# A change to a kernel

A Trainium2 kernel in raw Bass. Each change is traced through the code before it is run; then its result is given, and at the end why.

## The inputs

From the reference program:

~~~python
D_MODEL = 1024
BATCH = 1
SEQ = 512
DEPTH = 1
DEC_BATCH = 8
DEC_SEQ = 4
PAST_LEN = 2048
PAGE_SIZE = 128
H_A = 8
NOPE_DIM = 64
ROPE_DIM = 32
V_DIM = 64
Q_LORA = 768
KV_LORA = 256
MLA_THETA = 10000.0
H_B = 8
HD_B = 64
ROT_B = HD_B // 4
ROPE_THETA = 500000.0
DILATIONS = ((128, 1), (512, 4), (2048, 16))
WIN_MAX = 2048
BAND_BLOCK = 128
Q_BLOCK = 128
D_FF = -(-8 * D_MODEL // (3 * 256)) * 256
PLE_DIM = 256
EPS = 1e-6
NEG_INF = -1e30
B_WIDTH = H_B * HD_B
_A_END = Q_LORA + KV_LORA + ROPE_DIM
SPLIT_POINTS = (Q_LORA, Q_LORA + KV_LORA, _A_END, _A_END + B_WIDTH, _A_END + 2 * B_WIDTH)
IN_WIDTH = _A_END + 3 * B_WIDTH
MIX_WIDTH = H_A * V_DIM + H_B * HD_B
kernel_name = 'hybrid_mla_dilated_swa_decoder_step'
_drawn_inputs = setup_inputs
def setup_inputs(seed: int = 0) -> dict:
    key = jax.random.key(seed)
    keys = list(jax.random.split(key, 40))
    f32 = jnp.float32
    def nrm(shape, scale=1.0):
        return jax.random.normal(keys.pop(), shape, f32) * scale
    def gain(n):
        return 1.0 + 0.05 * jax.random.normal(keys.pop(), (DEPTH, n), f32)
    def dense(i, o):
        return nrm((DEPTH, i, o), i ** -0.5)
    n_pages = PAST_LEN // PAGE_SIZE
    n_used = DEC_BATCH * n_pages
    n_pool = n_used + max(1, n_used // 4)
    win_buf = min(WIN_MAX, PAST_LEN)
    page_table = jax.random.permutation(keys.pop(), n_pool)[:n_used].reshape(DEC_BATCH, n_pages).astype(jnp.int32)
    return {
        'x_prompt': nrm((BATCH, SEQ, D_MODEL)),
        'x_sample': nrm((DEC_BATCH, DEC_SEQ, D_MODEL)),
        'cache_latent': nrm((DEPTH, n_pool, PAGE_SIZE, KV_LORA)),
        'cache_krope': nrm((DEPTH, n_pool, PAGE_SIZE, ROPE_DIM)),
        'cache_swa_k': nrm((DEPTH, DEC_BATCH, win_buf, H_B, HD_B)),
        'cache_swa_v': nrm((DEPTH, DEC_BATCH, win_buf, H_B, HD_B)),
        'page_table': page_table,
        'p_prompt': nrm((DEPTH, BATCH, SEQ, PLE_DIM)),
        'p_sample': nrm((DEPTH, DEC_BATCH, DEC_SEQ, PLE_DIM)),
        'g_attn': gain(D_MODEL),
        'w_in': dense(D_MODEL, IN_WIDTH),
        'g_qa': gain(Q_LORA),
        'w_qb': dense(Q_LORA, H_A * (NOPE_DIM + ROPE_DIM)),
        'g_kva': gain(KV_LORA),
        'w_kvb': dense(KV_LORA, H_A * (NOPE_DIM + V_DIM)),
        'g_qn': gain(NOPE_DIM),
        'g_qr': gain(ROPE_DIM),
        'g_kn': gain(NOPE_DIM),
        'g_kr': gain(ROPE_DIM),
        'g_qs': gain(HD_B),
        'g_ks': gain(HD_B),
        'g_oa': gain(H_A * V_DIM),
        'g_ob': gain(B_WIDTH),
        'w_o': dense(MIX_WIDTH, D_MODEL),
        'g_ffn': gain(D_MODEL),
        'w_gate': dense(D_MODEL, D_FF),
        'w_up': dense(D_MODEL, D_FF),
        'w_down': dense(D_FF, D_MODEL),
        'g_ple': gain(D_MODEL),
        'w_ple_gate': dense(D_MODEL, D_MODEL),
        'b_ple_gate': nrm((DEPTH, D_MODEL), 0.02),
        'w_ple_proj': dense(PLE_DIM, D_MODEL),
    }
def setup_inputs(seed=0):
    import zlib
    import numpy as np
    out = dict(_drawn_inputs(seed))
    spreads = {}
    factors = {'g_qr': 5.034, 'g_kn': 2.971, 'g_ple': 8.0, 'b_ple_gate': 52.78}
    for name, (base, spread) in spreads.items():
        noise = np.random.default_rng([zlib.crc32(name.encode()), seed]).standard_normal(out[name].shape)
        drawn = base * np.exp(spread * noise) if base else spread * noise
        out[name] = __import__('jax').numpy.asarray(drawn.astype(out[name].dtype))
    for name, factor in factors.items():
        out[name] = (out[name] * factor).astype(out[name].dtype)
    return out
~~~

## The kernel

This version passes the check below. Parts that the changes do not touch are left out, as marked.

~~~python
from contextlib import ExitStack
import concourse.bass as bass
from concourse import mybir
F32 = mybir.dt.float32
F32R = mybir.dt.float32r
I32 = mybir.dt.int32
ACT = mybir.ActivationFunctionType
ALU = mybir.AluOpType
AX = mybir.AxisListType
ADD_ALL = bass.bass_isa.ReduceOp.add
MAX_ALL = bass.bass_isa.ReduceOp.max
P = 128
D = 1024
KD = D // P
NP_ = 512
NB, NQ = 8, 4
NS = NB * NQ
T = NP_ + NS
HT = T // 2
H = 8
NOPE, ROPE, HQ = 64, 32, 96
QL, KVL = 768, 256
KQ, KC = QL // P, KVL // P
DFF = 2816
KF = DFF // P
HD = 64
HP = H // 2
PAST, PAGE = 2048, 128
NPG = PAST // PAGE
POOL = 160
PLE = 256
EPS = 1e-6
NEG = -1e30
SC_A = HQ ** -0.5
SC_B = HD ** -0.5
NIN = 21
NU = 17
U_CQ, U_LAT, U_KR, U_QS, U_KS = 0, 6, 8, 9, 13
HALVES = (12, 10)
SLOT = HALVES[0] * P
REC = 512
STR = (PAST - REC) // 16
NKW = 896 + NS
LOOP_LINKS = 9
NT_W = 9
PR = 8
C_ONE, C_B64, C_B96, C_RS, C_RQ, C_ID = (i * P for i in range(6))
C_MA = 6 * P
C_MB = C_MA + 512
C_CS = C_MB + 512
C_SS = C_CS + T
C_CQ = C_SS + T
C_SQ = C_CQ + T
C_MN = C_SQ + T
C_MW = C_MN + NB * 32
C_MX = C_MW + 896
NC_ = C_MX + NB * 32
G_ATT, G_FFN, G_PLE, B_PLE, G_QA, G_KVA, G_Q, G_K, G_QS, G_KS, G_OA, G_OB, G_EPS, NG = (
    0, 8, 16, 24, 32, 38, 40, 41, 42, 43, 44, 48, 52, 53)
W_IN, W_QB = 0, NIN
W_O = W_QB + H
W_GU = W_O + KD
W_DN = W_GU + 2 * HALVES[0]
W_GU2 = W_DN + KD
W_DN2 = W_GU2 + 2 * HALVES[1]
W_PL = W_DN2 + KD
def build(nc, x, cst, gains, win, wqb, wk, wv, wkt, wo, wgu, wdn, wdn2, wpl, plt, pgt, pgk, pgl, ck, cv, pt,
          y, o_lat, o_kr, o_ks, o_vs, o_ck, o_cv):
    with ExitStack() as ctx:
        place = [-(-nc.sbuf_base // 32) * 32]
        def at(name, shape, off, dt=F32):
            return nc.alloc_sbuf_tensor_at(name, shape, dt, offset=off)
        def room(cols):
            off = place[0]
            place[0] = off + -(-cols * 4 // 32) * 32
            assert place[0] <= nc.sbuf_usable_end, place[0]
            return off
        def sb(name, shape, dt=F32):
            n = 1
            for x in shape[1:]:
                n *= x
            return at(name, shape, room(n), dt)
        def sem(name):
            return ctx.enter_context(nc.semaphore(name))
        hT = sb("hT", [P, KD, T])
        o_a, o_b, o_big = room(KD * T), room(KD * T), room(25 * T)
        aT = at("aT", [P, KD, T], o_a)
        aHi = at("aHi", [P, KD, T], o_a, F32R)
        aLo = at("aLo", [P, KD, T], o_b, F32R)
        big = at("big", [P, 25 * T], o_big)
        uT = big[:, 0:NU * T].rearrange("p (t n) -> p t n", n=T)
        QT = big[:, NU * T:].rearrange("p (t n) -> p t n", n=T)
# ... lines 93 to 100 left out
        KT = kv1[:, :].rearrange("p (t n) -> p t n", n=T)
# ... lines 102 to 115 left out
        C = sb("C", [P, NC_])
        G = sb("G", [P, NG])
        wK = sb("wK", [P, KC, 512])
        wV = sb("wV", [P, KC, 512])
        sq = sb("sq", [P, 2, T])
        R = sb("R", [P, 2, T])
        tmp = sb("tmp", [P, 2, T])
        att = at("att", [P, 4, 512], o_split)
        pr = att
        sqK = att[:, 0:2, :]
        sRaw = att[:, 2:4, :].rearrange("p a (t c) -> p (a t) c", c=64)
        S = sq[:, :, :].rearrange("p a n -> p (a n)")[:, 0:544].rearrange("p (t c) -> p t c", c=32)
        E = sq[:, :, :].rearrange("p a n -> p (a n)")[:, 544:1088].rearrange("p (t c) -> p t c", c=32)
# ... lines 129 to 147 left out
        mx = sb("mx", [P, 32])
        mxa = sb("mxa", [P, 32])
        es = sb("es", [P, 32])
        st = sb("st", [P, 16])
        ptab = sb("ptab", [1, NB * NPG], I32)
        ps = [ctx.enter_context(nc.psum_tensor(f"ps{i}", [P, 2, 512], F32)) for i in range(4)]
        s_c, s_c2, s_x, s_g, s_wk, s_wkt, s_plt, s_pt = (sem(n) for n in (
# ... lines 155 to 158 left out
        h_tmp, h_hi, h_lo, pl_hi, pl_lo = (sem(n) for n in ("hid_tmp", "hid_hi", "hid_lo", "plt_hi", "plt_lo"))
        cq_hi, cq_lo = sem("cq_hi"), sem("cq_lo")
        w_used = sem("unit_done")
        n_sq, n_squ, n_rt, n_out, n_rot, n_nc, n_rope = (sem(n) for n in (
            "norm_sq", "norm_summed", "norm_root", "norm_out", "rot_mm", "rope_cos", "rope_out"))
        vs_mm, vs_ev, in_ev, qb_ev, k_mm, k_ev, v_mm, v_ev = (sem(n) for n in (
            "vs_mm", "vs_ev", "in_ev", "qb_ev", "k_mm", "k_ev", "v_mm", "v_ev"))
# ... lines 166 to 186 left out
        out_c, out_s, out_y = sem("copies_out"), sem("states_out"), sem("y_out")
        def cm(off, rows=slice(0, P), n=P):
            return C[rows, off:off + n]
        FULL, LO, MID = slice(0, P), slice(0, HQ), slice(NOPE, HQ)
        groups = []
        def group(tiles, rows, ones, n, gain, w=T, rope=None, split=None):
            groups.append(dict(src=tiles, dst=tiles, rows=rows, ones=ones, n=n, gain=gain, w=w, rope=rope, split=split))
            return len(groups) - 1
        a_split = (aHi, aLo)
        g_x = group([hT[:, k, :] for k in range(KD)], FULL, cm(C_ONE), D, G_ATT, split=a_split)
        g_cq = group([uT[:, k, :] for k in range(KQ)], FULL, cm(C_ONE), QL, G_QA)
        g_lat = group([uT[:, U_LAT + k, :] for k in range(KC)], FULL, cm(C_ONE), KVL, G_KVA)
        g_kr = group([uT[MID, U_KR, :]], MID, C[MID, C_B96 + NOPE:C_B96 + HQ], ROPE, G_K, rope=(C_RQ, C_CQ, C_SQ))
        g_qs = [group([uT[:, U_QS + i, :]], FULL, cm(C_B64), HD, G_QS, rope=(C_RS, C_CS, C_SS)) for i in range(HP)]
        g_ks = [group([uT[:, U_KS + i, :]], FULL, cm(C_B64), HD, G_KS, rope=(C_RS, C_CS, C_SS)) for i in range(HP)]
        g_qh = [group([QT[LO, h, :]], LO, C[LO, C_B96:C_B96 + HQ], None, G_Q, rope=(C_RQ, C_CQ, C_SQ)) for h in range(H)]
        LOW = slice(0, NOPE)
        g_kh = [group([KT[LOW, h, 0:NP_]], LOW, C[LOW, C_B96:C_B96 + NOPE], NOPE, G_K, w=NP_) for h in range(H)]
        g_oa = group([aT[:, k, :] for k in range(HP)], FULL, cm(C_ONE), H * HD, G_OA, split=a_split)
        g_ob = group([aT[:, HP + k, :] for k in range(HP)], FULL, cm(C_ONE), H * HD, G_OB, split=(aHi[:, HP:KD, :], aLo[:, HP:KD, :]))
        g_f = group([hT[:, k, :] for k in range(KD)], FULL, cm(C_ONE), D, G_FFN, split=a_split)
        g_p = group([hT[:, k, :] for k in range(KD)], FULL, cm(C_ONE), D, G_PLE, split=a_split)
        tiles_before = [sum(len(g["src"]) for g in groups[:i]) for i in range(len(groups) + 1)]
        ropes_before = [sum(g["rope"] is not None for g in groups[:i]) for i in range(len(groups) + 1)]
        splits_before = [sum(len(g["src"]) for g in groups[:i] if g["split"]) for i in range(len(groups) + 1)]
        def norm_squares(g):
            q = groups[g]
            rows, w = q["rows"], q["w"]
            for j, src in enumerate(q["src"]):
                k = tiles_before[g] + j
                if k >= 2:
                    nc.scalar.wait_ge(n_squ, k - 1)
                nc.scalar.activation(sq[rows, k % 2, 0:w], src, ACT.Square).then_inc(n_sq, 1)
        def norm_root(g):
            q = groups[g]
            rows, w = q["rows"], q["w"]
            nc.scalar.wait_ge(n_squ, tiles_before[g + 1])
            if g >= 2:
                nc.scalar.wait_ge(n_out, g - 1)
            scale = 1.0 / q["n"] if rows == FULL else 1.0
            nc.scalar.activation(R[rows, g % 2, 0:w].rearrange("p (a n) -> p a n", a=2),
                                 ps[2 + g % 2][rows, :, 0:w // 2], ACT.Sqrt, scale=scale,
                                 bias=G[rows, G_EPS:G_EPS + 1]).then_inc(n_rt, 1)
        def act_hi(g):
            q = groups[g]
            for j in range(len(q["src"])):
                k = splits_before[g] + j
                nc.scalar.wait_ge(n_tmp, k + 1)
                nc.scalar.activation(q["split"][0][:, j, :], tmp[:, k % 2, :], ACT.Copy).then_inc(n_hi, 1)
        def act_norms(gs, between=None):
            norm_squares(gs[0])
            for i, g in enumerate(gs):
                if i + 1 < len(gs):
                    norm_squares(gs[i + 1])
                norm_root(g)
                if between and i == 0:
                    between()
                if groups[g]["split"]:
                    act_hi(g)
        def dve_lo(g, j):
            q = groups[g]
            k = splits_before[g] + j
            nc.vector.wait_ge(n_hi, k + 1)
            nc.vector.tensor_tensor(q["split"][1][:, j, :], tmp[:, k % 2, :], q["split"][0][:, j, :].bitcast(F32),
                                    ALU.subtract).then_inc(n_lo, 1)
        def act_weight(u, width, i=0):
            nc.scalar.wait_ge(w_in_[u % 2], i * 8 + 16 * (u // 2 + 1))
            if u >= 2:
                nc.scalar.wait_ge(w_used, i + (u - 1))
            nc.scalar.activation(wHi[:, u % 2, 0:width], ring[:, u % 2, 0:width], ACT.Copy).then_inc(w_hi, 1)
        def dve_weight(u, width, i=0):
            nc.vector.wait_ge(w_hi, i + (u + 1))
            nc.vector.tensor_tensor(wLo[:, u % 2, 0:width], ring[:, u % 2, 0:width], wHi[:, u % 2, 0:width].bitcast(F32),
                                    ALU.subtract).then_inc(w_lo, 1)
        def pe_norm(g):
            q = groups[g]
            rows, hw = q["rows"], q["w"] // 2
            if g >= 2:
                nc.tensor.wait_ge(n_rt, g - 1)
            for j in range(len(q["src"])):
                k = tiles_before[g] + j
                nc.tensor.wait_ge(n_sq, k + 1)
                for a in range(2):
                    last = nc.tensor.matmul(ps[2 + g % 2][rows, a, 0:hw], q["ones"], sq[rows, k % 2, a * hw:(a + 1) * hw],
                                            start=(j == 0), stop=(j == len(q["src"]) - 1))
                last.then_inc(n_squ, 1)
        def pe_rot(g):
            q = groups[g]
            rows, w, i = q["rows"], q["w"], ropes_before[g]
            nc.tensor.wait_ge(n_out, g + 1)
            if i >= 1:
                nc.tensor.wait_ge(n_rope, i)
            for a in range(2):
                last = nc.tensor.matmul(ps[1][rows, a, 0:HT], C[rows, q["rope"][0] + rows.start:q["rope"][0] + rows.stop],
                                        q["dst"][0][:, a * HT:(a + 1) * HT], start=True, stop=True)
            last.then_inc(n_rot, 1)
        def pe_norms(gs):
            for i, g in enumerate(gs):
                pe_norm(g)
                if i and groups[gs[i - 1]]["rope"]:
                    pe_rot(gs[i - 1])
            if groups[gs[-1]]["rope"]:
                pe_rot(gs[-1])
        def pool_cos(g):
            q = groups[g]
            rows, i = q["rows"], ropes_before[g]
            nc.gpsimd.wait_ge(n_out, g + 1)
            if i >= 1:
                nc.gpsimd.wait_ge(n_rope, i)
            nc.gpsimd.tensor_tensor(tmp[rows, 0, :], q["dst"][0], C[rows, q["rope"][1]:q["rope"][1] + T],
                                    ALU.mult).then_inc(n_nc, 1)
        chain = dict(base=0, n=0)
        def link(ins):
            chain["n"] += 1
            ins.then_inc(dve, 1)
            nc.vector.wait_ge(dve, chain["base"] + chain["n"])
        def dve_scale(g, between=None):
            q = groups[g]
            rows, w = q["rows"], q["w"]
            nc.vector.wait_ge(n_rt, g + 1)
            link(nc.vector.reciprocal(R[rows, g % 2, 0:w], R[rows, g % 2, 0:w]))
            for j, (src, dst) in enumerate(zip(q["src"], q["dst"])):
                gc = q["gain"] + (j if len(q["src"]) > 1 else 0)
                if q["split"]:
                    k = splits_before[g] + j
                    if k >= 2:
                        nc.vector.wait_ge(n_lo, k - 1)
                    nc.vector.scalar_tensor_tensor(out=tmp[:, k % 2, :], in0=src, scalar=G[rows, gc:gc + 1], in1=R[rows, g % 2, 0:w],
                                                   op0=ALU.mult, op1=ALU.mult).then_inc(n_tmp, 1)
                    if j == 1 and between:
                        between()
                    if j >= 1:
                        dve_lo(g, j - 1)
                    continue
                last = nc.vector.scalar_tensor_tensor(out=dst, in0=src, scalar=G[rows, gc:gc + 1], in1=R[rows, g % 2, 0:w],
                                                      op0=ALU.mult, op1=ALU.mult)
            if q["split"]:
                dve_lo(g, len(q["src"]) - 1)
                nc.vector.wait_ge(n_lo, splits_before[g + 1])
                nc.vector.sem_inc(n_out, 1)
            else:
                last.then_inc(n_out, 1)
        def dve_rope(g):
            q = groups[g]
            rows, i = q["rows"], ropes_before[g]
            nc.vector.wait_ge(n_rot, i + 1)
            link(nc.vector.tensor_tensor(tmp[rows, 1, :].rearrange("p (a n) -> p a n", a=2), ps[1][rows, :, 0:HT],
                                         C[rows, q["rope"][2]:q["rope"][2] + T].rearrange("p (a n) -> p a n", a=2),
                                         ALU.mult))
            nc.vector.wait_ge(n_nc, i + 1)
            nc.vector.tensor_tensor(q["dst"][0], tmp[rows, 0, :], tmp[rows, 1, :], ALU.add).then_inc(n_rope, 1)
        def dve_norms(gs):
            for i, g in enumerate(gs):
                dve_scale(g)
                if i and groups[gs[i - 1]]["rope"]:
                    dve_rope(gs[i - 1])
            if groups[gs[-1]]["rope"]:
                dve_rope(gs[-1])
        RUN1 = [g_cq, g_lat, g_kr]
        RUN2 = g_qs + g_ks
        RUN3 = g_qh + g_kh
        def mm3(u, cols, pair, rows, x, i=0, k0=0, nk=KD, kw=P, step=0, parts=None):
            if i is not None:
                nc.tensor.wait_ge(w_lo, i + (u + 1))
            hi, lo = wHi[:, u % 2, :], wLo[:, u % 2, :]
            for k in range(nk):
                if step:
                    nc.tensor.wait_ge(parts or n_lo, step + k)
                c = slice((k0 + k) * kw, (k0 + k) * kw + cols)
                for z, (w, xx) in enumerate(((hi, x[0]), (hi, x[1]), (lo, x[0]))):
                    for a in range(2):
                        ins = nc.tensor.matmul(pair[rows, a, 0:HT], w[:, c], xx[:, k, a * HT:(a + 1) * HT],
                                               start=(k == 0 and z == 0), stop=(k == nk - 1 and z == 2))
            return ins
        def sp_weight(u, src, i=0):
            if u >= 2:
                nc.sync.wait_ge(w_lo, i + (u - 1))
            nc.sync.dma_start(ring[:, u % 2, 0:src.shape[-1]], src).then_inc(w_in_[u % 2], 16)
        def sp_weight_loop(u0, n, src):
            pairs = src.rearrange("(f j) p n -> j f p n", j=2)
            with nc.sync.Fori(0, n // 2) as f:
                for j in range(2):
                    sp_weight(u0 + j, pairs[j, bass.ds(f, 1), :, :].rearrange("a p n -> p (a n)"), f * 2)
        units = [(h, i) for h in range(2 * H) for i in range(4)]
        def heads(h):
            if h < H:
                return QT[LO, h, :], KT[LO, h, :], vA
            r = slice((h % 2) * HD, (h % 2) * HD + HD)
            c = (h - H) // 2
            return uT[r, U_QS + c, :], uT[r, U_KS + c, :], vB
        W_WIDE, QB_WIDE, PL_WIDE = KD * P, KQ * HQ, (KD + 2) * P
        DN_WIDE = tuple(n * P for n in HALVES)
# ... lines 379 to 401 left out
                def load_page_T(t):
                    src = bass.ds(page[t], 1)
                    sp.dma_start(pgT[:, t % PR, :], pgt[src, :, :].rearrange("a p n -> p (a n)")).then_inc(pg_in[t % PR], 16)
                    sp.dma_start(pgR[MID, t % PR, :], pgk[src, :, :].rearrange("a p n -> p (a n)")).then_inc(pg_in[t % PR], 16)
# ... lines 406 to 437 left out
        def _(pool):
            HALF = (PAST - NQ) // 2
            def copy_k(b, z):
                c = slice(2 * z, 2 * z + 2)
                pool.dma_start(o_ck[b, c].rearrange("c p n -> (c p n)").rearrange("(a n) -> a n", a=32),
                               ck[b, c].rearrange("c p n -> (c p n)").rearrange("(a n) -> a n", a=32)).then_inc(out_c, 16)
            def copy_v(b, z):
                pool.dma_start(o_cv[b, z * HALF:(z + 1) * HALF, :],
                               cv[b, NQ + z * HALF:NQ + (z + 1) * HALF, :]).then_inc(out_c, 16)
# ... lines 447 to 488 left out
        def _(act):
# ... lines 490 to 493 left out
            def in_copy(m):
                act.wait_ge(w_used, W_IN + m + 1)
                rows = MID if m == U_KR else FULL
                dst = uT[rows, m, :] if m < NU else QT[:, m - NU, :]
                act.activation(dst.rearrange("p (a n) -> p a n", a=2), ps[m % 2][rows, :, 0:HT], ACT.Copy).then_inc(in_ev, 1)
                act_weight(m + 2, W_WIDE if m + 2 < NIN else QB_WIDE)
            for m in range(U_QS):
                in_copy(m)
            act.wait_ge(in_ev, U_QS)
            act_norms(RUN1)
            for m in range(U_QS, NIN):
                in_copy(m)
            for k in range(KQ):
                act.wait_ge(n_out, g_cq + 1)
                act.activation(aHi[:, k, :], uT[:, k, :], ACT.Copy).then_inc(cq_hi, 1)
            for t in range(5):
                act.wait_ge(vs_mm, t + 1)
                act.activation(vB[:, t, :] if t < 4 else vNew[:, :], ps[1][0:P if t < 4 else NS, t % 2, :], ACT.Copy).then_inc(vs_ev, 1)
            for h in range(H):
                norm_squares(RUN2[h])
                act.wait_ge(w_used, W_QB + h + 1)
                act.activation(QT[LO, h, :].rearrange("p (a n) -> p a n", a=2), ps[0][LO, :, 0:HT], ACT.Copy).then_inc(qb_ev, 1)
                norm_root(RUN2[h])
                act_weight(W_QB + h + 2, QB_WIDE if h + 2 < H else W_WIDE) if h + 2 < H else None
            for h in range(H):
                act.wait_ge(k_mm, h + 1)
                act.activation(KT[LOW, h, 0:NP_], ps[0][LOW, h % 2, :], ACT.Copy).then_inc(k_ev, 1)
            for t in range(4):
                act.wait_ge(v_mm, t + 1)
                act.activation(vA[:, t, :], ps[0][:, t % 2, :], ACT.Copy).then_inc(v_ev, 1)
            act.wait_ge(v_mm, 5)
            act.wait_ge(n_rope, ropes_before[RUN2[-1] + 1])
            act.activation(tmp[0:NS, 0, 0:512], ps[0][0:NS, 0, :], ACT.Square).then_inc(kn_sq, 1)
            act.wait_ge(tn_mm, 1)
            act.activation(latNew[:, :], ps[0][0:NS, 1, 0:KVL], ACT.Copy).then_inc(tn_ev, 1)
            act.wait_ge(k_ev, H)
            act.wait_ge(qb_ev, H)
            act_norms(RUN3)
            act.wait_ge(kn_ss, 1)
            act.activation(rkN[:, :], rkN[:, :], ACT.Sqrt, scale=1.0 / NOPE, bias=G[0:NS, G_EPS:G_EPS + 1]).then_inc(k_rt, 1)
            for n in range(len(units) + 4):
                if n < len(units):
# ... lines 536 to 576 left out
                def gate_up(f, j, nxt):
                    act_weight(w0 + 2 * j + 2, nxt[0], f * 4)
                    act.wait_ge(w_used, f * 4 + (w0 + 2 * j + 2))
                    act.wait_ge(h_tmp, f * 2 + (before + j))
                    act.activation(tmp[:, j, :].rearrange("p (a n) -> p a n", a=2), ps[2 * j][:, :, 0:HT],
                                   ACT.Silu).then_inc(gu_act, 1)
                    act_weight(w0 + 2 * j + 3, nxt[1], f * 4)
                    act.wait_ge(h_tmp, f * 2 + (before + j + 1))
                    dst = hidHi[:, bass.ds(f * 2 + j, 1), :].rearrange("p a n -> p (a n)")
                    act.activation(dst, sq[:, j, :], ACT.Copy).then_inc(h_hi, 1)
# ... lines 587 to 604 left out
            def act_ple(m, j, more):
                act.wait_ge(w_used, m + (W_PL + j + 1))
                act.wait_ge(pl_mul, m + j)
                act.activation(tmp[:, j, :].rearrange("p (a n) -> p a n", a=2), ps[2 * j][:, :, 0:HT],
                               ACT.Sigmoid, bias=G[:, bass.ds(m + (B_PLE + j), 1)]).then_inc(pl_act, 1)
                if more:
                    act_weight(W_PL + j + 2, PL_WIDE, m)
# ... lines 612 to 617 left out
        def _(pe):
# ... lines 619 to 621 left out
            def in_tile(m):
                if m >= 2:
                    pe.wait_ge(in_ev, m - 1)
                cols, rows = (HQ, LO) if m == U_KR else (P, FULL)
                mm3(W_IN + m, cols, ps[m % 2], rows, a_split, step=1 if m == 0 else 0).then_inc(w_used, 1)
            for m in range(U_QS + 2):
                in_tile(m)
            for g in RUN1:
                pe_norm(g)
            for m in range(U_QS + 2, NIN):
                in_tile(m)
            pe.wait_ge(in_ev, NIN)
            for t in range(5):
                n = P if t < 4 else NS
                if t >= 2:
# ... lines 637 to 643 left out
            for h in range(H):
                if h:
                    pe.wait_ge(qb_ev, h)
                mm3(W_QB + h, HQ, ps[0], LO, a_split, nk=KQ, kw=HQ, step=0 if h else 1, parts=cq_lo).then_inc(w_used, 1)
                pe_norm(RUN2[h])
                if h:
                    pe_rot(RUN2[h - 1])
            pe_rot(RUN2[-1])
            pe.wait_ge(s_wk, 32)
            pe.wait_ge(qb_ev, H)
# ... lines 654 to 801 left out
                def gate_up(f, j, step=0):
                    pe.wait_ge(gu_ev[j], f + before // 2)
                    for z in range(2):
                        mm3(w0 + 2 * j + z, P, ps[2 * j + z], FULL, a_split, i=f * 4, step=0 if z else step).then_inc(w_used, 1)
# ... lines 806 to 824 left out
            def ple(m, j, step=0):
                pe.wait_ge(pl_ev[j], m)
                mm3(W_PL + j, P, ps[2 * j], FULL, a_split, i=m * 2, step=step)
                mm3(W_PL + j, P, ps[2 * j + 1], FULL, (plHi, plLo), i=None, k0=KD, nk=2).then_inc(w_used, 1)
            ple(0, 0, splits_before[g_p] + 1)
            ple(0, 1)
# ... lines 831 to 834 left out
        def _(v):
            v.wait_ge(s_x, 16)
            v.wait_ge(s_g, 16)
            v.wait_ge(s_c, 16)
            dve_scale(g_x, lambda: (dve_weight(0, W_WIDE), dve_weight(1, W_WIDE)))
            def in_weight(m):
                dve_weight(m + 2, W_WIDE if m + 2 < NIN else QB_WIDE)
            for m in range(U_QS):
                in_weight(m)
            for g in RUN1:
                dve_scale(g)
            for m in range(U_QS, NIN):
                in_weight(m)
            v.wait_ge(w_used, NIN)
            for k in range(KQ):
                v.wait_ge(cq_hi, k + 1)
                v.tensor_tensor(aLo[:, k, :], uT[:, k, :], aHi[:, k, :].bitcast(F32), ALU.subtract).then_inc(cq_lo, 1)
            v.wait_ge(s_c2, 16)
            dve_rope(g_kr)
            for h in range(H):
                dve_scale(RUN2[h])
                if h + 2 < H:
                    dve_weight(W_QB + h + 2, QB_WIDE)
                if h:
                    dve_rope(RUN2[h - 1])
            dve_rope(RUN2[-1])
            v.wait_ge(n_rope, 1)
            v.wait_ge(w_used, W_QB + H)
            v.tensor_copy(KT[MID, :, 0:NP_], uT[MID, U_KR:U_KR + 1, 0:NP_].broadcast_to([ROPE, H, NP_])).then_inc(kr_b, 1)
            v.wait_ge(kn_sq, 1)
            v.tensor_reduce(rkN[:, :], tmp[0:NS, 0, 0:512].rearrange("p (h d) -> p h d", h=H), AX.X, ALU.add).then_inc(kn_ss, 1)
            v.wait_ge(qb_ev, H)
            v.wait_ge(k_ev, H)
# ... lines 868 to 982 left out
                def gate_up(f, j, nxt):
                    dve_weight(w0 + 2 * j + 2, nxt, f * 4)
                    v.wait_ge(gu_act, f * 2 + (before + j + 1))
                    v.tensor_tensor(sq[:, j, :].rearrange("p (a n) -> p a n", a=2), ps[2 * j + 1][:, :, 0:HT],
                                    tmp[:, j, :].rearrange("p (a n) -> p a n", a=2), ALU.mult).then_inc(h_tmp, 1)
                    dve_weight(w0 + 2 * j + 3, nxt, f * 4)
                    v.wait_ge(h_hi, f * 2 + (before + j + 1))
                    one = bass.ds(f * 2 + j, 1)
                    v.tensor_tensor(hidLo[:, one, :].rearrange("p a n -> p (a n)"), sq[:, j, :],
                                    hidHi[:, one, :].rearrange("p a n -> p (a n)").bitcast(F32), ALU.subtract).then_inc(h_lo, 1)
                    v.sem_inc(gu_ev[j], 1)
# ... lines 994 to 999 left out
                def down(m, j, u, wide, i):
                    dve_weight(u, wide, i)
                    v.wait_ge(w_used, m + (wd + j + 1))
                    h2 = hT[:, bass.ds(m + j, 1), :].rearrange("p t (a n) -> p (t a) n", a=2)
                    v.tensor_tensor(h2, ps[j][:, :, 0:HT], h2, ALU.add).then_inc(dn_ev[j], 1)
# ... lines 1005 to 1016 left out
            def ple(m, j, more):
                v.wait_ge(pl_act, m + (j + 1))
                t2 = tmp[:, j, :].rearrange("p (a n) -> p a n", a=2)
                o2 = sq[:, j, :].rearrange("p (a n) -> p a n", a=2)
                v.tensor_tensor(o2, ps[2 * j + 1][:, :, 0:HT], t2, ALU.mult).then_inc(pl_mul, 1)
                if more:
                    dve_weight(W_PL + j + 2, PL_WIDE, m)
                v.wait_ge(pl_mul, m + (j + 1))
                h2 = hT[:, bass.ds(m + j, 1), :].rearrange("p t (a n) -> p (t a) n", a=2)
                v.tensor_tensor(h2, o2, h2, ALU.add).then_inc(pl_ev[j], 1)
# ... lines 1027 to 1031 left out
def constants():
# ... lines 1033 to 1041 left out
    pos = np.concatenate([np.arange(NP_), np.tile(PAST + np.arange(NQ), NB)]).astype(np.float32)
    def rope(rot, cs, sn, starts, half, theta):
        inv = np.float32(theta) ** (-np.arange(half, dtype=np.float32) / np.float32(half))
        ang = pos[None] * inv[:, None]
        c[:, cs:cs + T] = 1
        for s0 in starts:
            for j in range(half):
                a, b = s0 + j, s0 + half + j
                c[b, rot + a] = -1
                c[a, rot + b] = 1
                c[a, cs:cs + T] = c[b, cs:cs + T] = np.cos(ang[j])
                c[a, sn:sn + T] = c[b, sn:sn + T] = np.sin(ang[j])
    rope(C_RS, C_CS, C_SS, (0, 64), 8, 500000.0)
    rope(C_RQ, C_CQ, C_SQ, (64,), 16, 10000.0)
    def multiplicity(dist):
        n = sum((dist >= 0) & (dist <= w) & (dist % d == 0) for w, d in ((128, 1), (512, 4), (2048, 16)))
        return np.where(n > 0, np.log(np.maximum(n, 1)) / SC_B, NEG)
# ... lines 1059 to 1065 left out
    c[:NS, C_MW:C_MW + 896] = np.tile(multiplicity(PAST + q[:, None] - key[None]), (H, 1))
    for b in range(NB):
        same_t = (np.arange(NS)[None] // NQ == b)
        dist_t = q[:, None] - np.arange(NS)[None] % NQ
        same = (np.arange(NS)[:, None] // NQ == b)
        dist = q[None] - np.arange(NS)[:, None] % NQ
        c[:, C_MN + b * 32:C_MN + (b + 1) * 32] = NEG
        c[:NS, C_MN + b * 32:C_MN + (b + 1) * 32] = np.tile(np.where(same & (dist >= 0), 0, NEG), (1, H))
        c[:NS, C_MX + b * 32:C_MX + (b + 1) * 32] = np.tile(np.where(same_t, multiplicity(dist_t), NEG), (H, 1))
    return c
def kernel(**inputs):
# ... lines 1077 to 1080 left out
    def tiles(w, width, start=0):
        k = w.shape[0] // P
        return w[:, start:start + width].reshape(k, P, width).transpose(1, 0, 2).reshape(P, k * width)
    def feat(x):
        return x.T.reshape(-1, P, x.shape[0]).transpose(1, 0, 2)
# ... lines 1086 to 1132 left out
    args = [nc.dram_tensor(f"in_{k}", v.shape, mybir.dt.from_np(v.dtype), kind="ExternalInput").ap() for k, v in arr.items()]
    args += [nc.dram_tensor(f"out_{k}", s, F32, kind="ExternalOutput").ap() for k, s in outs.items()]
# ... lines 1135 to 1137 left out
    def rows(x, width):
        x = x.reshape(width, T).T
        return x[:NP_], x[NP_:]
# ... lines 1141 to 1152 left out
~~~

## The check

Each version is built for the chip and then run in the instruction-level simulator with its race detector on. The run must end, and the outputs must be finite and agree with the reference within bounds. A version can fail by a data race, a semaphore race, a deadlock, NaN or inf, wrong values, a read of memory that it has not written, or a refusal by the build. The simulator fills memory that was never written with NaN and refuses most reads of bytes that still belong to an earlier tile.

## Change 1, to the kernel above

~~~diff
--- before.py
+++ after.py
@@ -33,6 +33,7 @@
 NEG = -1e30
 SC_A = HQ ** -0.5
 SC_B = HD ** -0.5
+STARTS = (0, P, 2 * P, 3 * P, T - P)
 NIN = 21
 NU = 17
 U_CQ, U_LAT, U_KR, U_QS, U_KS = 0, 6, 8, 9, 13
@@ -118,7 +119,7 @@
         wK = sb("wK", [P, KC, 512])
         wV = sb("wV", [P, KC, 512])
         sq = sb("sq", [P, 2, T])
-        R = sb("R", [P, 2, T])
+        R = sb("R", [P, 2, len(STARTS) * P])
         tmp = sb("tmp", [P, 2, T])
         att = at("att", [P, 4, 512], o_split)
         pr = att
@@ -148,6 +149,7 @@
         mx = sb("mx", [P, 32])
         mxa = sb("mxa", [P, 32])
         es = sb("es", [P, 32])
+        rms = sb("rms", [P, 2, 2 * len(STARTS)])
         st = sb("st", [P, 16])
         ptab = sb("ptab", [1, NB * NPG], I32)
         ps = [ctx.enter_context(nc.psum_tensor(f"ps{i}", [P, 2, 512], F32)) for i in range(4)]
@@ -159,6 +161,7 @@
         h_tmp, h_hi, h_lo, pl_hi, pl_lo = (sem(n) for n in ("hid_tmp", "hid_hi", "hid_lo", "plt_hi", "plt_lo"))
         cq_hi, cq_lo = sem("cq_hi"), sem("cq_lo")
         w_used = sem("unit_done")
+        n_rc, n_rep, n_bc = sem("norm_reciprocal"), sem("norm_repeated"), sem("norm_spread")
         n_sq, n_squ, n_rt, n_out, n_rot, n_nc, n_rope = (sem(n) for n in (
             "norm_sq", "norm_summed", "norm_root", "norm_out", "rot_mm", "rope_cos", "rope_out"))
         vs_mm, vs_ev, in_ev, qb_ev, k_mm, k_ev, v_mm, v_ev = (sem(n) for n in (
@@ -193,22 +196,31 @@
             groups.append(dict(src=tiles, dst=tiles, rows=rows, ones=ones, n=n, gain=gain, w=w, rope=rope, split=split))
             return len(groups) - 1
         a_split = (aHi, aLo)
-        g_x = group([hT[:, k, :] for k in range(KD)], FULL, cm(C_ONE), D, G_ATT, split=a_split)
-        g_cq = group([uT[:, k, :] for k in range(KQ)], FULL, cm(C_ONE), QL, G_QA)
-        g_lat = group([uT[:, U_LAT + k, :] for k in range(KC)], FULL, cm(C_ONE), KVL, G_KVA)
-        g_kr = group([uT[MID, U_KR, :]], MID, C[MID, C_B96 + NOPE:C_B96 + HQ], ROPE, G_K, rope=(C_RQ, C_CQ, C_SQ))
-        g_qs = [group([uT[:, U_QS + i, :]], FULL, cm(C_B64), HD, G_QS, rope=(C_RS, C_CS, C_SS)) for i in range(HP)]
-        g_ks = [group([uT[:, U_KS + i, :]], FULL, cm(C_B64), HD, G_KS, rope=(C_RS, C_CS, C_SS)) for i in range(HP)]
-        g_qh = [group([QT[LO, h, :]], LO, C[LO, C_B96:C_B96 + HQ], None, G_Q, rope=(C_RQ, C_CQ, C_SQ)) for h in range(H)]
+        ONE, TWO, B96 = C[:, C_ONE:C_ONE + 1], C[:, C_B64:C_B64 + P:HD], C[LO, C_B96:C_B96 + P:NOPE]
+        g_x = group([hT[:, k, :] for k in range(KD)], FULL, ONE, D, G_ATT, split=a_split)
+        g_cq = group([uT[:, k, :] for k in range(KQ)], FULL, ONE, QL, G_QA)
+        g_lat = group([uT[:, U_LAT + k, :] for k in range(KC)], FULL, ONE, KVL, G_KVA)
+        g_kr = group([uT[MID, U_KR, :]], MID, C[MID, C_B96 + NOPE:C_B96 + NOPE + 1], ROPE, G_K, rope=(C_RQ, C_CQ, C_SQ))
+        g_qs = [group([uT[:, U_QS + i, :]], FULL, TWO, HD, G_QS, rope=(C_RS, C_CS, C_SS)) for i in range(HP)]
+        g_ks = [group([uT[:, U_KS + i, :]], FULL, TWO, HD, G_KS, rope=(C_RS, C_CS, C_SS)) for i in range(HP)]
+        g_qh = [group([QT[LO, h, :]], LO, B96, None, G_Q, rope=(C_RQ, C_CQ, C_SQ)) for h in range(H)]
         LOW = slice(0, NOPE)
-        g_kh = [group([KT[LOW, h, 0:NP_]], LOW, C[LOW, C_B96:C_B96 + NOPE], NOPE, G_K, w=NP_) for h in range(H)]
-        g_oa = group([aT[:, k, :] for k in range(HP)], FULL, cm(C_ONE), H * HD, G_OA, split=a_split)
-        g_ob = group([aT[:, HP + k, :] for k in range(HP)], FULL, cm(C_ONE), H * HD, G_OB, split=(aHi[:, HP:KD, :], aLo[:, HP:KD, :]))
-        g_f = group([hT[:, k, :] for k in range(KD)], FULL, cm(C_ONE), D, G_FFN, split=a_split)
-        g_p = group([hT[:, k, :] for k in range(KD)], FULL, cm(C_ONE), D, G_PLE, split=a_split)
+        g_kh = [group([KT[LOW, h, 0:NP_]], LOW, C[LOW, C_B96:C_B96 + 1], NOPE, G_K, w=NP_) for h in range(H)]
+        g_oa = group([aT[:, k, :] for k in range(HP)], FULL, ONE, H * HD, G_OA, split=a_split)
+        g_ob = group([aT[:, HP + k, :] for k in range(HP)], FULL, ONE, H * HD, G_OB, split=(aHi[:, HP:KD, :], aLo[:, HP:KD, :]))
+        g_f = group([hT[:, k, :] for k in range(KD)], FULL, ONE, D, G_FFN, split=a_split)
+        g_p = group([hT[:, k, :] for k in range(KD)], FULL, ONE, D, G_PLE, split=a_split)
         tiles_before = [sum(len(g["src"]) for g in groups[:i]) for i in range(len(groups) + 1)]
         ropes_before = [sum(g["rope"] is not None for g in groups[:i]) for i in range(len(groups) + 1)]
+        reps_before = [sum(g["ones"].shape[-1] == 2 for g in groups[:i]) for i in range(len(groups) + 1)]
         splits_before = [sum(len(g["src"]) for g in groups[:i] if g["split"]) for i in range(len(groups) + 1)]
+        def chunks(g):
+            return len(STARTS) if groups[g]["w"] == T else 4, groups[g]["ones"].shape[-1]
+        def sums_at(g):
+            n, nh = chunks(g)
+            return ps[2 + g % 2][:, 1, NOPE:NOPE + n * nh]
+        def spread(g, rows):
+            return ps[2 + g % 2][rows, :, :].rearrange("p a n -> p (a n)")[:, 0:groups[g]["w"]]
         def norm_squares(g):
             q = groups[g]
             rows, w = q["rows"], q["w"]
@@ -219,14 +231,20 @@
                 nc.scalar.activation(sq[rows, k % 2, 0:w], src, ACT.Square).then_inc(n_sq, 1)
         def norm_root(g):
             q = groups[g]
-            rows, w = q["rows"], q["w"]
+            n, nh = chunks(g)
             nc.scalar.wait_ge(n_squ, tiles_before[g + 1])
             if g >= 2:
-                nc.scalar.wait_ge(n_out, g - 1)
-            scale = 1.0 / q["n"] if rows == FULL else 1.0
-            nc.scalar.activation(R[rows, g % 2, 0:w].rearrange("p (a n) -> p a n", a=2),
-                                 ps[2 + g % 2][rows, :, 0:w // 2], ACT.Sqrt, scale=scale,
-                                 bias=G[rows, G_EPS:G_EPS + 1]).then_inc(n_rt, 1)
+                nc.scalar.wait_ge(n_bc, g - 1)
+            scale = 1.0 / q["n"] if q["rows"] == FULL else 1.0
+            nc.scalar.activation(rms[:, g % 2, 0:n * nh], sums_at(g), ACT.Sqrt, scale=scale,
+                                 bias=G[:, G_EPS:G_EPS + 1]).then_inc(n_rt, 1)
+        def act_repeat(g):
+            n, nh = chunks(g)
+            if nh == 1:
+                return
+            nc.scalar.wait_ge(n_rc, g + 1)
+            nc.scalar.activation(R[:, g % 2, 0:n * P].rearrange("p (m r) -> p m r", r=HD),
+                                 rms[:, g % 2, 0:n * nh].unsqueeze(2).broadcast_to([P, n * nh, HD]), ACT.Copy).then_inc(n_rep, 1)
         def act_hi(g):
             q = groups[g]
             for j in range(len(q["src"])):
@@ -239,10 +257,13 @@
                 if i + 1 < len(gs):
                     norm_squares(gs[i + 1])
                 norm_root(g)
+                act_repeat(g)
                 if between and i == 0:
                     between()
-                if groups[g]["split"]:
-                    act_hi(g)
+                if i and groups[gs[i - 1]]["split"]:
+                    act_hi(gs[i - 1])
+            if groups[gs[-1]]["split"]:
+                act_hi(gs[-1])
         def dve_lo(g, j):
             q = groups[g]
             k = splits_before[g] + j
@@ -260,16 +281,34 @@
                                     ALU.subtract).then_inc(w_lo, 1)
         def pe_norm(g):
             q = groups[g]
-            rows, hw = q["rows"], q["w"] // 2
+            n, nh = chunks(g)
             if g >= 2:
                 nc.tensor.wait_ge(n_rt, g - 1)
             for j in range(len(q["src"])):
                 k = tiles_before[g] + j
                 nc.tensor.wait_ge(n_sq, k + 1)
-                for a in range(2):
-                    last = nc.tensor.matmul(ps[2 + g % 2][rows, a, 0:hw], q["ones"], sq[rows, k % 2, a * hw:(a + 1) * hw],
-                                            start=(j == 0), stop=(j == len(q["src"]) - 1))
+                for c in range(n):
+                    last = nc.tensor.matmul(sums_at(g)[:, c * nh:(c + 1) * nh], sq[q["rows"], k % 2, STARTS[c]:STARTS[c] + P],
+                                            q["ones"], start=(j == 0 and c == 0),
+                                            stop=(j == len(q["src"]) - 1 and c == n - 1))
                 last.then_inc(n_squ, 1)
+        def pe_spread(g):
+            n, nh = chunks(g)
+            if nh == 1:
+                nc.tensor.wait_ge(n_rc, g + 1)
+            else:
+                nc.tensor.wait_ge(n_rep, reps_before[g] + 1)
+            if g >= 2:
+                nc.tensor.wait_ge(n_out, g - 1)
+            for c in range(n):
+                new = slice(0, P) if c < 4 else slice(P - NS, P)
+                if nh == 1:
+                    src = rms[new, g % 2, c:c + 1].broadcast_to([new.stop - new.start, P])
+                else:
+                    src = R[new, g % 2, c * P:(c + 1) * P]
+                last = nc.tensor.transpose(ps[2 + g % 2][:, c // 4, (c % 4) * P:(c % 4) * P + (new.stop - new.start)],
+                                           src, C[new, C_ID + new.start:C_ID + P])
+            last.then_inc(n_bc, 1)
         def pe_rot(g):
             q = groups[g]
             rows, w, i = q["rows"], q["w"], ropes_before[g]
@@ -281,12 +320,13 @@
                                         q["dst"][0][:, a * HT:(a + 1) * HT], start=True, stop=True)
             last.then_inc(n_rot, 1)
         def pe_norms(gs):
-            for i, g in enumerate(gs):
-                pe_norm(g)
-                if i and groups[gs[i - 1]]["rope"]:
-                    pe_rot(gs[i - 1])
-            if groups[gs[-1]]["rope"]:
-                pe_rot(gs[-1])
+            for i in range(len(gs) + 2):
+                if i < len(gs):
+                    pe_norm(gs[i])
+                if 1 <= i <= len(gs):
+                    pe_spread(gs[i - 1])
+                if i >= 2 and groups[gs[i - 2]]["rope"]:
+                    pe_rot(gs[i - 2])
         def pool_cos(g):
             q = groups[g]
             rows, i = q["rows"], ropes_before[g]
@@ -300,25 +340,28 @@
             chain["n"] += 1
             ins.then_inc(dve, 1)
             nc.vector.wait_ge(dve, chain["base"] + chain["n"])
+        def dve_recip(g):
+            n, nh = chunks(g)
+            nc.vector.wait_ge(n_rt, g + 1)
+            nc.vector.reciprocal(rms[:, g % 2, 0:n * nh], rms[:, g % 2, 0:n * nh]).then_inc(n_rc, 1)
         def dve_scale(g, between=None):
             q = groups[g]
             rows, w = q["rows"], q["w"]
-            nc.vector.wait_ge(n_rt, g + 1)
-            link(nc.vector.reciprocal(R[rows, g % 2, 0:w], R[rows, g % 2, 0:w]))
+            nc.vector.wait_ge(n_bc, g + 1)
             for j, (src, dst) in enumerate(zip(q["src"], q["dst"])):
                 gc = q["gain"] + (j if len(q["src"]) > 1 else 0)
                 if q["split"]:
                     k = splits_before[g] + j
                     if k >= 2:
                         nc.vector.wait_ge(n_lo, k - 1)
-                    nc.vector.scalar_tensor_tensor(out=tmp[:, k % 2, :], in0=src, scalar=G[rows, gc:gc + 1], in1=R[rows, g % 2, 0:w],
+                    nc.vector.scalar_tensor_tensor(out=tmp[:, k % 2, :], in0=src, scalar=G[rows, gc:gc + 1], in1=spread(g, rows),
                                                    op0=ALU.mult, op1=ALU.mult).then_inc(n_tmp, 1)
                     if j == 1 and between:
                         between()
                     if j >= 1:
                         dve_lo(g, j - 1)
                     continue
-                last = nc.vector.scalar_tensor_tensor(out=dst, in0=src, scalar=G[rows, gc:gc + 1], in1=R[rows, g % 2, 0:w],
+                last = nc.vector.scalar_tensor_tensor(out=dst, in0=src, scalar=G[rows, gc:gc + 1], in1=spread(g, rows),
                                                       op0=ALU.mult, op1=ALU.mult)
             if q["split"]:
                 dve_lo(g, len(q["src"]) - 1)
@@ -336,12 +379,13 @@
             nc.vector.wait_ge(n_nc, i + 1)
             nc.vector.tensor_tensor(q["dst"][0], tmp[rows, 0, :], tmp[rows, 1, :], ALU.add).then_inc(n_rope, 1)
         def dve_norms(gs):
-            for i, g in enumerate(gs):
-                dve_scale(g)
-                if i and groups[gs[i - 1]]["rope"]:
-                    dve_rope(gs[i - 1])
-            if groups[gs[-1]]["rope"]:
-                dve_rope(gs[-1])
+            for i in range(len(gs) + 2):
+                if i < len(gs):
+                    dve_recip(gs[i])
+                if 1 <= i <= len(gs):
+                    dve_scale(gs[i - 1])
+                if i >= 2 and groups[gs[i - 2]]["rope"]:
+                    dve_rope(gs[i - 2])
         RUN1 = [g_cq, g_lat, g_kr]
         RUN2 = g_qs + g_ks
         RUN3 = g_qh + g_kh
@@ -497,11 +541,11 @@
                 dst = uT[rows, m, :] if m < NU else QT[:, m - NU, :]
                 act.activation(dst.rearrange("p (a n) -> p a n", a=2), ps[m % 2][rows, :, 0:HT], ACT.Copy).then_inc(in_ev, 1)
                 act_weight(m + 2, W_WIDE if m + 2 < NIN else QB_WIDE)
-            for m in range(U_QS):
+            for m in range(U_QS + 2):
                 in_copy(m)
             act.wait_ge(in_ev, U_QS)
             act_norms(RUN1)
-            for m in range(U_QS, NIN):
+            for m in range(U_QS + 2, NIN):
                 in_copy(m)
             for k in range(KQ):
                 act.wait_ge(n_out, g_cq + 1)
@@ -514,6 +558,7 @@
                 act.wait_ge(w_used, W_QB + h + 1)
                 act.activation(QT[LO, h, :].rearrange("p (a n) -> p a n", a=2), ps[0][LO, :, 0:HT], ACT.Copy).then_inc(qb_ev, 1)
                 norm_root(RUN2[h])
+                act_repeat(RUN2[h])
                 act_weight(W_QB + h + 2, QB_WIDE if h + 2 < H else W_WIDE) if h + 2 < H else None
             for h in range(H):
                 act.wait_ge(k_mm, h + 1)
@@ -630,6 +675,8 @@
                 pe_norm(g)
             for m in range(U_QS + 2, NIN):
                 in_tile(m)
+                if m - U_QS - 2 < len(RUN1):
+                    pe_spread(RUN1[m - U_QS - 2])
             pe.wait_ge(in_ev, NIN)
             for t in range(5):
                 n = P if t < 4 else NS
@@ -646,8 +693,12 @@
                     pe.wait_ge(qb_ev, h)
                 mm3(W_QB + h, HQ, ps[0], LO, a_split, nk=KQ, kw=HQ, step=0 if h else 1, parts=cq_lo).then_inc(w_used, 1)
                 pe_norm(RUN2[h])
-                if h:
-                    pe_rot(RUN2[h - 1])
+                if h >= 1:
+                    pe_spread(RUN2[h - 1])
+                if h >= 2:
+                    pe_rot(RUN2[h - 2])
+            pe_spread(RUN2[-1])
+            pe_rot(RUN2[-2])
             pe_rot(RUN2[-1])
             pe.wait_ge(s_wk, 32)
             pe.wait_ge(qb_ev, H)
@@ -836,14 +887,19 @@
             v.wait_ge(s_x, 16)
             v.wait_ge(s_g, 16)
             v.wait_ge(s_c, 16)
+            dve_recip(g_x)
             dve_scale(g_x, lambda: (dve_weight(0, W_WIDE), dve_weight(1, W_WIDE)))
             def in_weight(m):
                 dve_weight(m + 2, W_WIDE if m + 2 < NIN else QB_WIDE)
-            for m in range(U_QS):
+            for m in range(U_QS + 2):
                 in_weight(m)
-            for g in RUN1:
-                dve_scale(g)
-            for m in range(U_QS, NIN):
+            dve_recip(g_cq)
+            dve_recip(g_lat)
+            dve_scale(g_cq)
+            dve_recip(g_kr)
+            dve_scale(g_lat)
+            dve_scale(g_kr)
+            for m in range(U_QS + 2, NIN):
                 in_weight(m)
             v.wait_ge(w_used, NIN)
             for k in range(KQ):
@@ -852,11 +908,15 @@
             v.wait_ge(s_c2, 16)
             dve_rope(g_kr)
             for h in range(H):
-                dve_scale(RUN2[h])
+                dve_recip(RUN2[h])
                 if h + 2 < H:
                     dve_weight(W_QB + h + 2, QB_WIDE)
-                if h:
-                    dve_rope(RUN2[h - 1])
+                if h >= 1:
+                    dve_scale(RUN2[h - 1])
+                if h >= 2:
+                    dve_rope(RUN2[h - 2])
+            dve_scale(RUN2[-1])
+            dve_rope(RUN2[-2])
             dve_rope(RUN2[-1])
             v.wait_ge(n_rope, 1)
             v.wait_ge(w_used, W_QB + H)
~~~

### Trace

1. The hunks in order.
   - `STARTS = (0, 128, 256, 384, 416)`: new token chunk starts, since T - P = 544 - 128 = 416.
   - `R` widens from 2x544 to 2x640 columns, and `rms` [128, 2, 10] is new.
   - Semaphores `n_rc`, `n_rep` and `n_bc` are new.
   - The groups take one or two ones columns as `ones`. `reps_before`, `chunks`, `sums_at` (bank 1 of `ps[2+g%2]`, from column 64) and `spread` (columns 0:`w`, so 0:544 across both banks where `w` is T) are new.
   - `norm_root` works on `rms` and waits on `n_bc`. `act_repeat` writes `R`. `act_norms` delays `act_hi` by one group.
   - `pe_norm` makes per-token sums; `pe_spread` transposes them back into `ps[2+g%2]`. `pe_norms` is staggered by two.
   - `dve_recip` is new, `dve_scale` waits on `n_bc` and reads PSUM, and `dve_norms` is staggered.
   - ACT's `in_copy` loop is split at U_QS + 2, and `act_repeat` joins the RUN2 loop.
   - PE issues `pe_spread` for RUN1 after individual `in_tile` calls, and staggers RUN2.
   - DVE splits `in_weight` at U_QS + 2, orders the RUN1 recips and scales by hand, and staggers RUN2.

2. Chunk sums. For `g_x`, n = 5 and nh = 1, so the outputs are columns 64 to 68 of bank 1. Operands are lhsT `sq[:, k%2, STARTS[c]:STARTS[c]+P]` (128 tokens) and rhs `[128, 1]`. Only `start=(j == 0 and c == 0)` marks a first matmul. Does c = 1 lose its first value? The Trainium skill (PSUM page) states that one first_mm clears the bits of the whole bank over the written quadrants, and a later write overwrites where the bit is clear. Chunk 1 therefore overwrites at j = 0 and accumulates at j >= 1. This closes. With nh = 2 there are 10 columns, 64 to 73, still inside the bank.

3. Spread operands. For c < 4, 128 tokens go to bank 0 at c*128. For c = 4, `new = slice(96, 128)` puts 32 columns in bank 1 at 0:32; chunk 4 starts at token 416, so its partitions 96 to 127 are tokens 512 to 543. The identity slice `C_ID + 96 : C_ID + 128` on partitions 96 to 127 is a 32x32 identity. The token count is right. With nh = 1 the source repeats one `rms` column 128 times, giving every output partition the same value. With nh = 2, `R` holds each value 64 times; 5 * 2 * 64 = 640 fits the widened `R`.

4. `dve_scale` takes `src` and `G` from SBUF and only `spread` from PSUM, so there is one PSUM tensor input, which VectorE permits. `rms` is written by ACT (`n_rt`), read and rewritten by DVE after `wait_ge(n_rt, g + 1)`, and read by PE after `n_rc`. ACT reuses the slot only after `wait_ge(n_bc, g - 1)`, meaning spread g - 2 has finished. This closes.

5. Group numbers: `g_x` = 0, `g_cq` = 1, `g_lat` = 2, `g_kr` = 3. U_QS = 9 and U_KS = 13 by the constant line, so U_QS + 2 = 11.

6. First trips. DVE does `dve_recip(g_x)`, then `dve_scale(g_x, ...)`, which needs `n_bc` >= 1. Lines 619 to 621 of PE are left out; if they call `pe_norms` for `g_x`, the new body does the norm at i = 0 and the spread at i = 1. Inside the scale, `dve_weight(0)` and `dve_weight(1)` bring `w_lo` to 2.

7. DVE next runs `for m in range(U_QS + 2): in_weight(m)`, m = 0 to 10, which is `dve_weight(2)` to `dve_weight(12)`. After m = 10, `w_lo` is 13. ACT's matching loop, also m = 0 to 10, gives `act_weight` up to 12, and its last `in_copy(10)` waits `w_used` >= 11.

8. PE runs `in_tile(0)` to `in_tile(10)`. In `mm3`, `nc.tensor.wait_ge(w_lo, i + (u + 1))` with i = 0 asks 1 to 11. This is met. The three `pe_norm` calls follow: `g_lat` waits `n_rt` >= 1, and `g_kr` waits `n_rt` >= 2, which `norm_root(g_cq)` supplies.

9. PE, m = 11: `in_tile(11)` waits `in_ev` >= 10 (ACT has made 11) and `w_lo` >= 12, both met. Then `pe_spread(g_cq)` waits `n_rc` >= 2, from `dve_recip(g_cq)`. `n_bc` becomes 2. ACT's `norm_root(g_kr)` waits exactly `n_bc` >= 2, so ACT proceeds.

10. PE, m = 12: `in_tile(12)` needs `in_ev` >= 11 and `w_lo` >= 13, both met. `pe_spread(g_lat)` waits `n_rc` >= 3 and `n_out` >= 1, both met. `n_bc` becomes 3.

11. PE, m = 13: `in_tile(13)` waits `in_ev` >= 12, which ACT gives in `in_copy(11)` after `act_norms`. Then `mm3` waits `w_lo` >= 14. Who makes the 14th increment? It is `dve_weight(13)`, issued by `in_weight(11)`, the first trip of DVE's `for m in range(U_QS + 2, NIN)`.

12. What does DVE do before that trip? `dve_recip(g_cq)`, `dve_recip(g_lat)`, `dve_scale(g_cq)` (`n_bc` >= 2, met), `dve_recip(g_kr)` (`n_rt` >= 4, met), `dve_scale(g_lat)` (`n_bc` >= 3, met), `dve_scale(g_kr)`. The last begins with `nc.vector.wait_ge(n_bc, g + 1)`, that is `n_bc` >= 4.

13. The fourth `n_bc` increment is `pe_spread(g_kr)`. PE issues it where `m - U_QS - 2` = 2, so m = 13, and after `in_tile(13)` on the same queue. PE stands at `w_lo` >= 14 with `w_lo` = 13; DVE stands at `n_bc` >= 4 with `n_bc` = 3. Could another instruction raise either? `w_lo` rises only through `dve_weight` on DVE, and `n_bc` only through `pe_spread` on PE. SP's `sp_weight` only reads `w_lo`, and ACT raises neither. The cycle stays closed, on every schedule.

14. Would a different reading of weight counts escape it? The weights run two ahead of the tiles: `in_weight(10)` covers unit 12, and tile 13 uses unit 13. The old order had DVE's RUN1 scales depend on `n_rt` only, with no PE instruction placed after `in_tile(13)`; the new third spread is what joins the two queues.

15. Bank sharing. After `n_bc` = 2, `dve_scale(g_cq)` reads `ps[3]` through bank 1 columns 0:32, while `norm_root(g_kr)` on ACT reads bank 1 columns 64:69. No wait orders these two reads. The PSUM page counts read against read by two engines on one bank and quadrant as a collision. The bytes are disjoint, and an actual overlap on a chip depends on timing.

16. RUN2 and `pe_norms` have a similar exposure: `pe_norm(g + 2)` writes bank 1 after only `n_rt` >= g + 1, while `dve_scale(g)` may still read bank 1 columns 0:32. Execution does not reach it.

17. Ranking: the PE/DVE wait cycle at tile 13 is certain and early. The same-bank reads of step 15 are taken as a lesser risk. The forecast is a deadlock, with PE at `w_lo` >= 14 and DVE at `n_bc` >= 4.

Verdict before the run: it deadlocks (chance of passing: 3 in 100).

### Result

The version failed with a data race.

~~~text
PsumBankConflict: PSUM bank conflict (core 0): PE WRITE(ps3) and the earlier PE WRITE(ps3) both use PSUM bank 7, partitions 0-31, and nothing orders them: the earlier instruction is PE instruction #618 and engine PE is only synchronized with PE instructions through #608. PSUM collision: two Tensor Engine matmuls from different row tiles (stationary operands at SBUF partitions 64 and 96, tiling mode 32x128) write the same PSUM bank quadrant (partitions 0-127 and 0-127) without ordering. The PE array runs different row tiles of one tiling mode concurrently; on trn2 this is NRT error 1004 (PSUM_COLLISION) at 4 or more fp32 columns per matmul and silently wrong sums at 1-2 columns.
Prior Instruction I-2887 :  PE Matmult out=[dt.float32@ps3_set+580:[[1024, 128], [1, 1]]] in=[dt.float32@C_65_set+344384:[[5376, 32], [1, 1]], dt.float32@sq_69_set+70048:[[1088, 32], [1, 128]]] start_tensor_calc=False stop_tensor_calc=True tile_size=(32, 128) tile_position=(64, 0)  update:S[norm_summed]++1
Current Instruction I-2943 :  PE Matmult out=[dt.float32@ps3_set+512:[[1024, 128], [1, 32]]] in=[dt.float32@C_65_set+516832:[[5376, 32], [1, 32]], dt.float32@rms_85_set+1934:[[20, 32], [0, 128]]] start_tensor_calc=True stop_tensor_calc=True is_transpose=True tile_size=(32, 128) tile_position=(96, 0)  update:S[norm_spread]++1
~~~

## Trying a fix

The prior matmul, I-2887, writes `ps3_set+580`, bank 1 column 68, from `sq` partitions 64 to 95: the last sum of `pe_norm(g_kr)`. The current one, I-2943, reads `rms` element 1934 = 96*20 + 10 + 4 and is the fifth transpose of `pe_spread(g_cq)`, row tile 96. Both groups are odd and share `ps[3]`. PE issues all three RUN1 sums before the first spread, and `n_rc` >= 2 does not cover `g_kr`'s sums. The change's RUN1 spread placement set this off. The repair tried here holds sums g + 2 until `dve_scale(g)` has released the bank: `pe_norm` waits on `n_out`, with `pe_spread(g_cq)` before `pe_norm(g_kr)`. That wait also orders the accesses of steps 15 and 16. The wait cycle of steps 11 to 13 needs `pe_spread(g_kr)` before tile 13.

~~~diff
--- before.py
+++ after.py
@@ -284,5 +284,5 @@
             n, nh = chunks(g)
             if g >= 2:
-                nc.tensor.wait_ge(n_rt, g - 1)
+                nc.tensor.wait_ge(n_out, g - 1)
             for j in range(len(q["src"])):
                 k = tiles_before[g] + j
@@ -672,10 +672,14 @@
             for m in range(U_QS + 2):
                 in_tile(m)
-            for g in RUN1:
-                pe_norm(g)
-            for m in range(U_QS + 2, NIN):
+            pe_norm(g_cq)
+            pe_norm(g_lat)
+            in_tile(U_QS + 2)
+            pe_spread(g_cq)
+            in_tile(U_QS + 3)
+            pe_norm(g_kr)
+            pe_spread(g_lat)
+            pe_spread(g_kr)
+            for m in range(U_QS + 4, NIN):
                 in_tile(m)
-                if m - U_QS - 2 < len(RUN1):
-                    pe_spread(RUN1[m - U_QS - 2])
             pe.wait_ge(in_ev, NIN)
             for t in range(5):
~~~

`n_out` >= 2 puts `g_kr`'s sums behind `g_cq`'s spread and scale; `n_rc` >= 4 then orders its own spread. Tiles 11 and 12 need only `w_lo` 12 and 13, and all RUN1 spreads now precede tile 13. The staggered runs keep spread g before sums g + 2, so the new wait closes no printed cycle. The left-out calls for `g_oa` to `g_p`, and attention's use of `ps[2]` and `ps[3]`, remain the risk; passing is somewhat likelier than not. Chance of passing: 66 in 100.

The patched version passed the check.

The pass confirms that the row-tile conflict is gone and no cycle remains at tile 13; nothing ran on a chip, and neither hunk was tested alone. The patch cures the fault. It gives up the overlap of sums g + 2 with `dve_scale(g)`, and tile 13 now queues behind all RUN1 spreads. For this message alone, with the spread moved as in the patch, a wait on `n_bc` in `pe_norm` would do; the wait on `n_out` is what also orders the accesses of steps 15 and 16. That the stall "needs `pe_spread(g_kr)` before tile 13" is too strong: `in_weight(11)` before `dve_scale(g_kr)` also breaks it.

## Why change 1 failed

The deciding rule is on the Trainium skill's PSUM page and in the message: different row tiles of one tiling mode must not write one bank and quadrant unordered. Before the change the `g_kr` sums were also row tile 64, but the norm code had no spread and so no row tile 96 writing `ps[3]`.

For such writes that overlap in time the page reports error 1004 at 4 or more fp32 columns per matmul and silently wrong sums at 1-2; the two matmuls here have 1 and 32 columns. Here 48 full-array matmuls of `in_tile(11)` and four transposes lie between, so an actual overlap on a chip is unclear.

The trace in hindsight. Step 3 noted that `new = slice(96, 128)` gives "a 32x32 identity", checked the token count, and never asked which row tile that selects. Step 9 then passed `pe_spread(g_cq)` on its `n_rc` wait without comparing it with the `pe_norm(g_kr)` already issued into the same bank. PE queue order was in effect taken as enough.

The cycle of steps 11 to 13 recounts correctly, but it lies two tiles later, so the conflict came first; the stall itself was not run. Step 17 therefore forecast the wrong failure, because its ranking left out the row-tile conflict.

The patched version lacks the cycle, since `pe_spread(g_kr)` now comes ahead of `in_tile(13)`. The bank sharing of steps 15 and 16 was real in the code, and the `n_out` wait in `pe_norm` orders it: sums g + 2, and so the root that reads them, come after `dve_scale(g)`.

To carry over. When a change adds matmuls whose operands start at partition 32, 64 or 96, list each one's row tile and output bank, and look for another row tile of the same mode writing that bank and quadrant with no wait that covers the earlier matmul, and no explicit drain, between; PE queue order is not enough.
